# A change to a kernel

A Trainium2 kernel in Tile. Each change is traced through the code before it is run; then its result is given, and at the end why.

## The inputs

From the reference program:

~~~python
D_MODEL = 1024
BATCH = 1
SEQ = 256
DEPTH = 1
ATTN_HEADS = 6
ATTN_HEAD_DIM = 64
ATTN_WIDTH = ATTN_HEADS * ATTN_HEAD_DIM
MOBA_BLOCK = 256
MOBA_TOPK = 3
MOBA_QUERY_CHUNK = 64
SSD_HEADS = 6
SSD_HEAD_DIM = 64
SSD_WIDTH = SSD_HEADS * SSD_HEAD_DIM
SSD_GROUPS = 2
SSD_STATE = 128
SSD_CONV = 4
SSD_CHUNK = 128
XBC_WIDTH = SSD_WIDTH + 2 * SSD_GROUPS * SSD_STATE
POOL_WINDOWS = (2, 4, 8, 16)
POOL_GROUPS = len(POOL_WINDOWS)
POOL_GROUP_DIM = 64
POOL_WIDTH = POOL_GROUPS * POOL_GROUP_DIM
MIX_WIDTH = ATTN_WIDTH + SSD_WIDTH + POOL_WIDTH
IN_PROJ_WIDTH = 3 * ATTN_WIDTH + SSD_WIDTH + XBC_WIDTH + SSD_HEADS + POOL_WIDTH
FFN_HIDDEN = ((8 * D_MODEL // 3 + 255) // 256) * 256
NORM_EPS = 1e-6
NEG_INF = -1e30
CTX_LEN = 256
GRID_W = 64
N_HEADS = 8
HEAD_DIM = 64
D_ATTN = N_HEADS * 2 * HEAD_DIM
D_HYENA = D_MODEL
SHORT_CONV = 3
FILTER_EMB = 33
FILTER_ORDER = 64
DECAY_TARGET = 1e-2
FAST_DECAY_PCT = 0.3
SLOW_DECAY_PCT = 1.5
D_FF = 2816
ROPE_THETA = 10000.0
def setup_inputs(seed=0):
    out = dict(first_inputs(seed))
    for name, value in second_inputs(seed + 1).items():
        if name != "x":
            out[name + "_2"] = value
    return out
def setup_inputs(seed=0):
    import zlib
    import numpy as np
    out = dict(_drawn_inputs(seed))
    spreads = {}
    factors = {'conv_b': 3.688,
     'b_ada_2': 3.528,
     'norm_g_2': 4.758,
     'hy_conv_b_2': 8.0,
     'filt_b1_2': 6.502,
     'filt_b2_2': 5.885,
     'filt_b3_2': 4.794,
     'filt_freq_2': 8.0,
     'lambda_k1_2': 8.0,
     'subln_g_2': 8.0}
    for name, (base, spread) in spreads.items():
        noise = np.random.default_rng([zlib.crc32(name.encode()), seed]).standard_normal(out[name].shape)
        drawn = base * np.exp(spread * noise) if base else spread * noise
        out[name] = jnp.asarray(drawn.astype(out[name].dtype))
    for name, factor in factors.items():
        out[name] = (out[name] * factor).astype(out[name].dtype)
    return out
~~~

## The kernel

This version passes the check below. Parts that the changes do not touch are left out, as marked.

~~~python
import math
from contextlib import ExitStack
import numpy as np
import concourse.bass as bass
import concourse.tile as tile
import concourse.bacc as bacc
from concourse import mybir
from concourse.bass_utils import run_bass_kernel_spmd
F32 = mybir.dt.float32
F32R = mybir.dt.float32r
I32 = mybir.dt.int32
AF = mybir.ActivationFunctionType
OP = mybir.AluOpType
AX = mybir.AxisListType
T = 256
DM = 1024
HID1 = 2816
HID2 = 2816
# ... lines 19 to 25 left out
def groups_of(npairs, per):
    out = []
    i = 0
    while i < npairs:
        n = min(per, npairs - i)
        out.append((i, n))
# ... lines 32 to 40 left out
PARAMS = Cols()
for _name, _n in (("norm_ffn", 8), ("norm_g", 48), ("b_ada", 72),
# ... lines 43 to 49 left out
def rows(v):
    v = np.asarray(v).reshape(1, -1)
    return np.broadcast_to(v, (128, v.shape[1]))
def pad128(v):
    out = np.zeros((128, 1), np.float32)
    out[:v.shape[0], 0] = v
    return out
def kblocks(w):
    k, n = w.shape
    return w.reshape(k // 128, 128, n).transpose(1, 0, 2)
def chunked(w, width=CHUNK):
    k, n = w.shape
    return np.ascontiguousarray(
        w.reshape(k // 128, 128, n // width, width).transpose(2, 1, 0, 3))
def wide(w):
    k, n = w.shape
    return np.ascontiguousarray(
        w.reshape(2, k // 256, 128, n // 512, 512).transpose(3, 0, 2, 1, 4))
def down_groups(w, groups):
    return np.concatenate([wide(w[p0 * 256:(p0 + n) * 256]).reshape(-1) for p0, n in groups])
CAT_ORDER = (4, 5, 6, 7, 3, 0, 1, 2)
GRP1 = groups_of(HID1 // 256, 4)
GRP2 = groups_of(HID2 // 256, 4)
def const_tables():
# ... lines 74 to 83 left out
    for g, w in enumerate((2, 4, 8, 16)):
# ... lines 85 to 122 left out
    lo = math.log(1e-2) / 1.5
    hi = math.log(1e-2) / 0.3
    sd = np.arange(DM - 1, dtype=f32) / f32(DM - 1)
    deltas = np.concatenate([f32(lo) * (f32(1) - sd) + f32(hi) * sd, [f32(hi)]]).astype(f32)
    arg = (-tl[:, None] * np.abs(deltas)[None, :]).astype(f32)
    dec = np.exp(arg.astype(np.float64)).astype(f32)
    t["decay"] = dec[even_odd].reshape(2, 128, DM).transpose(1, 0, 2)
    return {k: np.ascontiguousarray(v.astype(np.float32)) for k, v in t.items()}
def prep(i):
    a = {}
    g = {k: np.asarray(v) for k, v in i.items()}
    a["x"] = g["x"].reshape(2, 128, DM)
    a["ctx"] = g["ctx_2"].reshape(2, 128, DM)
    a["gmix"] = np.ascontiguousarray(cols(g["norm_mix"]))
    a["gfin"] = g["norm_final"].reshape(1, DM)
    p = {
        "norm_ffn": cols(g["norm_ffn"]),
# ... lines 140 to 161 left out
    a["w_out"] = wide(g["w_out"][0].reshape(8, 128, DM)[list(CAT_ORDER)].reshape(DM, DM))
    a["w_gu"] = chunked(g["w_gate_up"][0])
    a["w_dn"] = down_groups(g["w_down"][0], GRP1)
    a["w_ada"] = np.ascontiguousarray(g["w_ada_2"][0].T.reshape(72, 128, DM))
    for s in range(2):
        a[f"w_fi{s}"] = chunked(g["w_ff_in_2"][0, s])
        a[f"w_fo{s}"] = down_groups(g["w_ff_out_2"][0, s], GRP2)
# ... lines 169 to 175 left out
    a["fw4"] = np.ascontiguousarray(np.concatenate([g["filt_w4_2"][0][:, :DM], g["filt_w4_2"][0][:, DM:]], axis=0))
    a.update(const_tables())
    return a
def body(ctx, tc, A, out, dbg=None):
    nc = tc.nc
    V, S, P, PE = nc.vector, nc.scalar, nc.gpsimd, nc.tensor
    dbg = dbg or {}
    cst = ctx.enter_context(tc.tile_pool(name="cst", bufs=1))
    wp = ctx.enter_context(tc.tile_pool(name="wp", bufs=1))
# ... lines 185 to 188 left out
    def view(t, shape):
        n = 1
        for d_ in shape[1:]:
            n *= d_
        v = t[0:shape[0], 0:n]
        if len(shape) == 3:
            v = v.rearrange("p (a b) -> p a b", a=shape[1])
        elif len(shape) == 4:
            v = v.rearrange("p (a b c) -> p a b c", a=shape[1], b=shape[2])
        elif len(shape) == 5:
            v = v.rearrange("p (a b c d) -> p a b c d", a=shape[1], b=shape[2], c=shape[3])
        return v
    def new(pool, cap, shape, dt, name, tag, bufs):
        return view(pool.tile([128, cap], dt, name=name, tag=tag, bufs=bufs), shape)
    def s8(name, shape, dt=F32):
        return new(big, 2048, shape, dt, name, "s8", NB8)
    def t2(name, shape, dt=F32):
# ... lines 206 to 213 stand in the diff
        return new(tmp, 16, shape, F32, name, "tiny", 16)
    def mm_ps(name, shape):
        return new(psp, 512, shape, F32, name, "mm", 4)
    def sm_ps(name, shape):
        return new(psp, 512, shape, F32, name, "sm", 4)
    def show(name, ap):
        if name in dbg:
            nc.sync.dma_start(dbg[name], ap)
    def f(ap):
        return ap.bitcast(F32)
    x = s8("x", [128, 2, DM])
    ident = cst.tile([128, 128], F32, name="ident")
    prm = cst.tile([128, PARAMS.n], F32, name="prm")
    gmix = cst.tile([128, 8], F32, name="gmix")
    for tb in range(2):
# ... lines 229 to 233 left out
    def pc(name, j=0, n=1):
        o, _ = PARAMS.at[name]
        return prm[:, o + j:o + j + n]
    ones = cst.tile([128, 128], F32, name="ones")
    V.memset(ones, 1.0)
    def split(src, hi, lo, eng=None):
        S.copy(hi, src)
        (eng or V).tensor_tensor(lo, src, f(hi), op=OP.subtract)
    def chunk(src, kb, w, eng=None, parts=2, apart=False):
        raw = new(wp, 2048, [128, kb, w], F32, "raw", "raw", 3)
        h0 = (kb + 1) // 2
        halves_ = ((0, h0), (h0, kb))
        if parts == 2:
            nc.sync.dma_start(raw, src)
        else:
            for a, b in halves_:
                nc.sync.dma_start(raw[:, a:b], src[:, a:b])
        his, los = [], []
        for (a, b), eng in zip(halves_, eng if isinstance(eng, tuple) else (eng, eng)):
            if not apart:
                hi = new(wp, 1024, [128, b - a, w], F32R, "whi", "whi", 4)
                lo = new(wp, 1024, [128, b - a, w], F32R, "wlo", "wlo", 4)
            elif a == 0:
                whole = [s8("wbig", [128, kb, w], F32R) for _ in range(2)]
            if apart:
                hi, lo = (t[:, a:b] for t in whole)
            n = 2 * (b - a) // parts
            for c in range(0, b - a, n):
                split(raw[:, a + c:a + c + n], hi[:, c:c + n], lo[:, c:c + n], eng)
            his.append(hi)
            los.append(lo)
        def get(k, c0, c1):
            i, kk = (0, k) if k < h0 else (1, k - h0)
            return his[i][:, kk, c0:c1], los[i][:, kk, c0:c1]
        return get
    def flat(name, off, kb, w=CHUNK):
        src = A[name]
# ... lines 271 to 274 left out
        PE.matmul(ps, wh, xh, start=first, stop=False)
        PE.matmul(ps, wh, xl, start=False, stop=False)
        return PE.matmul(ps, wl, xh, start=False, stop=last)
    def fm_block(ps, get, c0, hh, hl, ks):
        for n, k in enumerate(ks):
            mm = mm3(ps, get(k, c0, c0 + 128), (hh(k), hl(k)), n == 0, n == len(ks) - 1)
        return mm
    def fm_pair(items, hh, hl, ks):
        for n, k in enumerate(ks):
            for ps, get, c0 in items:
                mm3(ps, get(k, c0, c0 + 128), (hh(k), hl(k)), n == 0, n == len(ks) - 1)
    def tm_block(ps, get, w, hh, hl, tb, ks):
        t0 = tb * 128
        for n, k in enumerate(ks):
            wh, wl = get(k, 0, w)
            xh, xl = hh(k)[:, t0:t0 + 128], hl(k)[:, t0:t0 + 128]
            PE.matmul(ps, xh, wh, start=n == 0, stop=False)
            PE.matmul(ps, xh, wl, start=False, stop=False)
            PE.matmul(ps, xl, wh, start=False, stop=n == len(ks) - 1)
    def wide_part(ps, get, hh, hl, tb, k0, n, first, last):
        t0 = tb * 128
        for i in range(n):
            wh, wl = get(i, 0, 512)
            xh, xl = hh(k0 + i)[:, t0:t0 + 128], hl(k0 + i)[:, t0:t0 + 128]
# ... lines 299 to 301 left out
    def kb_of(t):
        return lambda k: t[:, k, :]
    def rsqrt(y, m, n):
# ... lines 305 to 308 left out
        for _ in range(3):
# ... lines 310 to 312 left out
    def sumsq(dst, src, eng=None):
        n = src.shape[-1]
        jk = new(tmp, 512, [128, n], F32, "jq", "t2", 6) if n <= 512 else wada("jq", [128, n])
        if eng is V:
# ... lines 317 to 319 left out
    def rstd(parts, scale=None):
        k = parts.shape[1]
        m = tiny("m", [128, k])
        mh = tiny("mh", [128, k])
        y = tiny("y", [128, k])
        h = tiny("h", [128, k])
        col = [slice(j, j + 1) for j in range(k)]
        if scale is None:
            for j, c in enumerate(col):
                V.tensor_scalar(m[:, c], parts[:, j, 0:1], parts[:, j, 1:2], EPS * DM, op0=OP.add, op1=OP.add)
        else:
            for j, c in enumerate(col):
                V.tensor_scalar(m[:, c], parts[:, j, 0:1], parts[:, j, 1:2], scale[:, c], op0=OP.add, op1=OP.mult)
            for j, c in enumerate(col):
                V.tensor_scalar(m[:, c], m[:, c], scale[:, c], EPS * DM, op0=OP.mult, op1=OP.add)
        V.tensor_scalar(y.bitcast(I32), m.bitcast(I32), -0.5, 1597463007.0 + 5 * 2 ** 23, op0=OP.mult, op1=OP.add)
        V.tensor_scalar(mh, m, -0.5 / DM, None, op0=OP.mult)
        for _ in range(3):
            for c in col:
                V.scalar_tensor_tensor(h[:, c], y[:, c], y[:, c], mh[:, c], op0=OP.mult, op1=OP.mult)
            for c in col:
                V.scalar_tensor_tensor(y[:, c], h[:, c], 1.5, y[:, c], op0=OP.add, op1=OP.mult)
        return y
    def by_token(src, r, share=()):
        xn = s8("xn", [128, 2, DM])
        for tb in range(2):
            for c in range(2):
                cs = slice(c * 512, c * 512 + 512)
                if tb == 1 and c in share:
                    V.tensor_scalar(xn[:, tb, cs], src[:, tb, cs], r[tb], None, op0=OP.mult)
# ... lines 350 to 358 stand in the diff
                V.tensor_scalar(xn[:, cs], src[:, cs], r, None, op0=OP.mult)
            else:
                S.activation(xn[:, cs], src[:, cs], AF.Copy, scale=r)
        return xn
    def halves(r):
        return [r[:, tb:tb + 1] for tb in range(2)]
    def turn(src, p, ps=None, tbs=(0, 1)):
        if ps is None:
            ps = sm_ps("tr", [128, 2, T])
        for i in range(2):
            b = 2 * p + i
            for tb in tbs:
                PE.transpose(ps[:, i, tb * 128:tb * 128 + 128], src[:, tb, b * 128:b * 128 + 128], ident)
        return ps
    def scaled(ps, p, gcol, shift, hi, lo):
        if shift is None:
            for i in range(2):
                S.activation(hi(2 * p + i), ps[:, i], AF.Copy, scale=gcol(2 * p + i))
                V.scalar_tensor_tensor(lo(2 * p + i), ps[:, i], gcol(2 * p + i), f(hi(2 * p + i)),
                                       op0=OP.mult, op1=OP.subtract)
            return
        t = t2("nt", [128, 2, T])
        for i in range(2):
            b = 2 * p + i
            S.activation(t[:, i], ps[:, i], AF.Identity, bias=shift(b), scale=gcol(b))
            V.tensor_copy(hi(b), t[:, i])
            V.tensor_tensor(lo(b), t[:, i], f(hi(b)), op=OP.subtract)
# ... lines 386 to 412 stand in the diff
        nc.sync.dma_start(dst, bass.AP(tensor=grows.tensor, offset=grows.offset + i * DM, ap=[[0, 128], [1, DM]]))
    def bcast_tok(r):
        ps = sm_ps("rb", [128, T])
        for j in range(2):
            b = t1("rbc", [128, 128])
            V.tensor_copy(b, r[:, j:j + 1].to_broadcast([128, 128]))
            PE.matmul(ps[:, j * 128:j * 128 + 128], b, ident, start=True, stop=True)
        return ps
    def pair_new(nm):
        return s8(nm + "h", [128, 8, T], F32R), s8(nm + "l", [128, 8, T], F32R)
    def wada(name, shape):
        return new(tmp, DM, shape, F32, name, "wada", 3)
    hh, hl = pair_new("hx")
    K8 = list(range(8))
    HH, HL = kb_of(hh), kb_of(hl)
    get0 = chunk(A["w_in"][0], 8, 256, parts=4)
# ... lines 429 to 431 left out
    for tb in range(2):
        for c in range(2):
            sumsq(sq0[:, tb, c:c + 1], x[:, tb, c * 512:c * 512 + 512], V if tb else None)
    r0 = rstd(sq0)
# ... lines 436 to 438 left out
    cc = s8("cc", [128, 2, DM])
    mod = cst.tile([128, 72], F32, name="mod")
    modc = cst.tile([128, 40], F32, name="modc")
    def ada(j0, j1):
        for c in range(j0, j1):
            w = wada("wada", [128, DM])
            nc.sync.dma_start(w, A["w_ada"][c])
            if c < 40:
                jk = wada("jk", [128, DM])
                V.scalar_tensor_tensor(jk, w, 1.0, cc[:, 1], op0=OP.mult, op1=OP.mult, accum_out=modc[:, c:c + 1])
            V.scalar_tensor_tensor(w, w, 1.0, cc[:, 0], op0=OP.mult, op1=OP.mult, accum_out=mod[:, c:c + 1])
    kscr = nc.dram_tensor("kscr", [128, 4, DM], F32, kind="Internal").ap()
    fs = cst.tile([128, 8], F32, name="fsum")
    def hyena_filter():
# ... lines 453 to 464 left out
        for l in range(3):
# ... lines 466 to 470 left out
            V.tensor_scalar(y, ps, pc(("fb1", "fb2", "fb3")[l])[0:M_], pc("ffreq")[0:M_], op0=OP.add, op1=OP.mult)
            n = t1("fn", [M_, T])
            V.tensor_scalar(n, y, 1.0 / (2 * math.pi), MAGIC, op0=OP.mult, op1=OP.add)
            V.tensor_scalar(n, n, MAGIC, None, op0=OP.subtract)
# ... lines 475 to 481 left out
        fwt = s8("fwt", [128, 2048])
        fw4 = fwt[:, 0:DM]
        tf = fwt[:, DM:DM + 512].rearrange("p (a b) -> p a b", a=4)
# ... lines 485 to 487 left out
        for hf in range(2):
            cs = slice(hf * 512, hf * 512 + 512)
            fsd = s8("fsd", [128, 2, 2, 512])
            fab = []
            for tb in range(2):
                dec = t2("dec", [128, 512])
# ... lines 494 to 498 left out
                a = t2("fa", [128, 512])
# ... lines 500 to 504 left out
                V.tensor_tensor(fsd[:, 1, tb], a, dec, op=OP.subtract)
# ... lines 506 to 508 left out
                fab.append(a)
# ... lines 510 to 518 left out
            fsds.append(fsd)
            yield
        for hf, fsd in enumerate(fsds):
            cs = slice(hf * 512, hf * 512 + 512)
            for i in range(2):
                parts = []
                for par in (i, 1 - i):
                    ps = sm_ps("ks", [128, 512])
                    PE.matmul(ps, tf[:, 2 * par + i], fsd[:, i, par], start=True, stop=True)
                    kt = t2("kt", [128, 512])
                    S.copy(kt, ps)
                    parts.append(kt)
                ks = t2("kt", [128, 512])
                P.tensor_tensor(ks, parts[0], parts[1], op=OP.add)
                P.tensor_tensor(parts[0], parts[0], parts[1], op=OP.subtract)
                for m, k_ in enumerate((ks, parts[0])):
                    nc.sync.dma_start(kscr[:, 2 * i + m, cs], k_)
                yield
    filt = hyena_filter()
    next(filt)
    xc = s8("xc", [128, 7, T])
    qk1 = s8("qk1", [128, 6, T])
    vz1 = s8("vz1", [128, 6 * T])
    v1 = vz1[:, 0:768].rearrange("p (b c) -> p b c", b=2)
    z1 = vz1[:, 768:1536].rearrange("p (b c) -> p b c", b=3)
    plm = s8("plm", [128, 3, 2, 16 + T])
# ... lines 545 to 547 left out
    def evac_win(ps, items):
        for j, (nm, i) in enumerate(items):
            src = ps[j]
            if nm == "xbc":
# ... lines 552 to 555 left out
                S.activation(t, src, AF.Identity, bias=pc("conv_b", i), scale=pc("conv_w", 3 * 7 + i))
                for k in range(3):
                    d = 3 - k
                    V.scalar_tensor_tensor(t[:, d:], src[:, :T - d], pc("conv_w", k * 7 + i), t[:, d:],
                                           op0=OP.mult, op1=OP.add)
                S.activation(xc[:, i], t, AF.Silu)
            elif nm == "q":
                V.scalar_tensor_tensor(qk1[:, i], src, 0.125, rb0, op0=OP.mult, op1=OP.mult)
            elif nm == "k":
                V.tensor_tensor(qk1[:, 3 + i], src, rb0, op=OP.mult)
            elif nm == "p":
# ... lines 567 to 571 left out
    def win_chunk(c):
        get = chunk(A["w_in"][c], 8, 256, (None, P if c in (1,2,3,4,5,6,7,8,) else None)) if c else get0
        if c == 0:
            ps = [mm_ps("win", [128, T]) for _ in range(2)]
            fm_pair([(ps[ob], get, ob * 128) for ob in range(2)], HH, HL, K8)
        else:
            ps = mm_ps("win", [128, 2, T])
            ps = [ps[:, ob] for ob in range(2)]
            for ob in range(2):
                mm = fm_block(ps[ob], get, ob * 128, HH, HL, K8)
            win_mm[c] = mm.ins
        evac_win(ps, WIN_BLOCKS[2 * c:2 * c + 2])
    def v_chunk(nm, w):
        getv = chunk(A[nm], 8, w, (None, P))
        ps = mm_ps("p" + nm, [128, 2, w])
        for tb in range(2):
            tm_block(ps[:, tb], getv, w, HH, HL, tb, K8)
# ... lines 589 to 597 left out
    next(filt)
    win_chunk(2)
    ps = v_chunk("w_v1", 134)
    nc.sync.dma_start(tri, A["tri"])
    nc.sync.dma_start(smask, A["smask"])
    for tb in range(2):
        S.activation(v1[:, tb, 256:384], ps[:, tb, 0:128], AF.Copy, scale=r0[:, tb:tb + 1])
        V.scalar_tensor_tensor(dtr[:, tb], ps[:, tb, 128:134], r0[:, tb:tb + 1], pc("dt_bias", 0, 6),
# ... lines 606 to 614 left out
    V.tensor_scalar(den, ab, 2.0, None, op0=OP.add)
    V.reciprocal(den, den)
    V.tensor_tensor(ab, ab, den, op=OP.mult)
    s2_ = tiny("s2", [128, 2, 6])
    V.tensor_tensor(s2_, ab, ab, op=OP.mult)
# ... lines 620 to 623 left out
    V.scalar_tensor_tensor(pol, pol, 2.0, ab, op0=OP.add, op1=OP.mult)
    dt = tiny("dt", [128, 2, 6])
    V.scalar_tensor_tensor(dt, dtr, 0.0, pol, op0=OP.max, op1=OP.add)
    dta = tiny("dta", [128, 2, 6])
    V.scalar_tensor_tensor(dta, dt, -1.0, bc6(al), op0=OP.mult, op1=OP.mult)
    ps = sm_ps("acu", [128, 2, 6])
# ... lines 630 to 634 left out
    ps = sm_ps("tot", [128, 6])
    PE.matmul(ps, ones, dta[:, 0], start=True, stop=True)
    dend = tiny("dend", [128, 6])
    V.tensor_tensor(dend, ps, acum[:, 0], op=OP.subtract)
    S.activation(dend, dend, AF.Exp)
    ssb = s8("ssb", [128, 2048])
# ... lines 641 to 645 left out
        ps = sm_ps("xT", [128, 6, 64])
# ... lines 647 to 650 left out
    ps = sm_ps("bT", [128, 2, 128])
# ... lines 652 to 655 left out
    ps = sm_ps("stt", [128, 6, 64])
# ... lines 657 to 660 left out
    ps = sm_ps("G", [128, 4, 128])
# ... lines 662 to 666 left out
    def ssd_decay(h):
# ... lines 668 to 673 left out
        M = t2("M", [128, 3, 128])
        S.activation(M[:, 2], psa[:, 1], AF.Exp)
        for c in range(2):
            V.scalar_tensor_tensor(M[:, c], psa[:, c], acum[:, c, h:h + 1], smask, op0=OP.subtract, op1=OP.add)
# ... lines 678 to 682 left out
    for b in range(3):
        psy = sm_ps("psy", [128, T])
        for hh_ in range(2):
# ... lines 686 to 689 left out
            M = Ms.pop(h)
# ... lines 691 to 693 left out
        V.scalar_tensor_tensor(xc[:, b], xc[:, b], pc("d_skip", b), psy, op0=OP.mult, op1=OP.add)
    next(filt)
    win_chunk(5)
    next(filt)
    csrc = A["cc"]
    nc.sync.dma_start(cc, bass.AP(tensor=csrc.tensor, offset=csrc.offset, ap=[[0, 128], [DM, 2], [1, DM]]))
# ... lines 700 to 714 left out
    ps = sm_ps("gst", [128, 2, 2])
    for tb in range(2):
# ... lines 717 to 723 left out
    for tb in range(2):
        RB = t2("RB", [128, 2, 192])
        V.tensor_copy(RB, r[:, tb, :, None].to_broadcast([128, 2, 192]))
        rbs.append(RB.rearrange("p a b -> p (a b)"))
    for b in range(3):
        ps = sm_ps("rbg", [128, T])
        for tb in range(2):
            PE.matmul(ps[:, tb * 128:tb * 128 + 128], rbs[tb][:, b * 128:b * 128 + 128], ident, start=True, stop=True)
        t = t1("nt", [128, T])
        V.scalar_tensor_tensor(t, ys[:, b], pc("ssd_norm", b), ps, op0=OP.mult, op1=OP.mult)
        split(t, ch[:, 3 + b], cl[:, 3 + b])
    pinv = t2("pinv", [128, 2, T])
# ... lines 736 to 742 left out
    P.tensor_tensor(A0[:, :, D], pl[:, :, D], pl[:, :, sh(1)], op=OP.add)
    P.tensor_tensor(A1[64:128, 0, D], A0[64:128, 0, D], A0[64:128, 0, sh(2)], op=OP.add)
    P.tensor_tensor(A1[:, 1, D], A0[:, 1, D], A0[:, 1, sh(2)], op=OP.add)
    P.tensor_copy(A1[0:64, 0, D], A0[0:64, 0, D])
    P.tensor_tensor(A0[:, 1, D], A1[:, 1, D], A1[:, 1, sh(4)], op=OP.add)
    P.tensor_tensor(A1[64:128, 1, D], A0[64:128, 1, D], A0[64:128, 1, sh(8)], op=OP.add)
    P.tensor_copy(A1[0:64, 1, D], A0[0:64, 1, D])
    P.tensor_tensor(A1[:, :, D], A1[:, :, D], pinv, op=OP.mult)
    P.tensor_tensor(A1[:, :, D], A1[:, :, D], pl[:, :, D], op=OP.subtract)
    for b in range(2):
        ps = sm_ps("pp", [128, T])
        PE.matmul(ps, pw[:, b], A1[:, b, D], start=True, stop=True)
        S.activation(ch[:, 6 + b], ps, AF.Copy, scale=pc("pool_scale", b))
        V.scalar_tensor_tensor(cl[:, 6 + b], ps, pc("pool_scale", b), f(ch[:, 6 + b]), op0=OP.mult, op1=OP.subtract)
    for c in (6, 7, 8):
        win_chunk(c)
    ps = v_chunk("w_v0", 256)
    for tb in range(2):
        S.activation(v1[:, tb, 0:256], ps[:, tb], AF.Copy, scale=r0[:, tb:tb + 1])
    def att_soft(h):
# ... lines 763 to 767 left out
        sm = t2("sm", [128, 3, 128])
        nm = tiny("nm", [128, 2])
        ssum = tiny("ssum", [128, 2])
        for i, (c0, c1) in enumerate(((1, 3), (0, 1))):
# ... lines 772 to 776 left out
        for i, (c0, c1) in enumerate(((1, 3), (0, 1))):
# ... lines 778 to 784 left out
    for b in range(3):
        po = sm_ps("po", [128, T])
        for hh_ in range(2):
# ... lines 788 to 791 left out
            next(filt, None)
            sm = Ps.pop(h)
# ... lines 794 to 796 left out
            PT = t2("PT", [128, 3, 128])
            S.copy(PT, pt)
            PE.matmul(po[o:o + 64, :], v1[:, 0, h * 64:h * 64 + 64], PT[:, 0:2].rearrange("p a c -> p (a c)"),
                      start=True, stop=False)
            PE.matmul(po[o:o + 64, 128:256], v1[:, 1, h * 64:h * 64 + 64], PT[:, 2], start=False, stop=True)
        split(po, ch[:, b], cl[:, b])
    show("cat_h", f(ch))
    show("cat_l", f(cl))
    CH, CL = (lambda i: ch[:, CAT_ORDER[i]]), (lambda i: cl[:, CAT_ORDER[i]])
    sq1 = tiny("sq1", [128, 2, 2])
    hh, hl = pair_new("hf")
    HFH, HFL = kb_of(hh), kb_of(hl)
    wps = {(c, tb): mm_ps("wo", [128, 512]) for c in range(2) for tb in range(2)}
    for c in range(2):
        get = chunk(A["w_out"][c, 0], 4, 512, P)
# ... lines 812 to 826 stand in the diff
            d = x[:, tb, c * 512:c * 512 + 512]
            V.tensor_tensor(d, d, wps[c, tb], op=OP.add)
            sumsq(sq1[:, tb, c:c + 1], d)
# ... lines 830 to 862 stand in the diff
        ga = chunk(A[wname][p], 8, 256)
        ua = chunk(A[wname][npairs + p], 8, 256)
        pg = [mm_ps("pg", [128, 512]) for _ in range(2)]
        pu = [mm_ps("pu", [128, 512]) for _ in range(2)]
        if p == 0:
            for s_ in (1, 0):
                cs = slice(s_ * T, s_ * T + T)
                SH, SL = (lambda k: jh(k)[:, cs]), (lambda k: jl(k)[:, cs])
                for ob in range(2):
                    fm_pair([(pg[ob][:, cs], ga, ob * 128), (pu[ob][:, cs], ua, ob * 128)], SH, SL, K8)
        else:
            for ps, get in ((pg, ga), (pu, ua)):
                for ob in range(2):
                    fm_block(ps[ob], get, ob * 128, jh, jl, K8)
        for ob in range(2):
            a = new(tmp, 512, [128, 512], F32, "sg", "sg", 2)
            S.activation(a, pg[ob], AF.Silu)
            ins = V.tensor_tensor(a, a, pu[ob], op=OP.mult)
            split(a, hid[q][:, 0, ob], hid[q][:, 1, ob])
        return ins
    def piece(wdn, off, n, c, half, eng=None):
        return chunk(flat(wdn, off + (2 * c + half) * n * 128 * 512, n, 512), n, 512, eng)
    def down(wdn, off, kb, streams, first, last, tail=False, eng=None, ahead={}):
        n = kb // 2
        def load(c, half, eng=None):
            return ahead.get((c, half)) or piece(wdn, off, n, c, half, eng)
        if tail:
            (h_, l_), sink = streams[0]
            ps = {(c, tb): mm_ps("pd", [128, 512]) for c in range(2) for tb in range(2)}
            for c in range(2):
                get = load(c, 0)
                for tb in range(2):
                    wide_part(ps[c, tb], get, h_, l_, tb, 0, n, True, False)
            gets = [load(c, 1) for c in range(2)]
            for tb in range(2):
                for c in range(2):
                    wide_part(ps[c, tb], gets[c], h_, l_, tb, n, n, False, True)
                    sink(ps[c, tb], c, tb, first, last)
            return
        for c in range(2):
            ps = {(i, tb): mm_ps("pd", [128, 512]) for i in range(len(streams)) for tb in range(2)}
            for half in range(2):
                get = load(c, half, eng if c == 1 else None)
                for i, ((h_, l_), sink) in enumerate(streams):
                    for tb in range(2):
# ... lines 908 to 919 stand in the diff
            acc = (lambda k: hid[k // 4][:, (k // 2) % 2, 0, k % 2], lambda k: hid[k // 4][:, (k // 2) % 2, 1, k % 2])
            last = gi == len(groups) - 1
            if last and hook:
                hook()
            down(wdn, off, 2 * n, [(acc, sink)], gi == 0, last, tail and last)
            off += 2 * n * 128 * DM
    ADA1 = (1, 1, 2, 1, 2, 1, 2, 1, 2, 1, 2)
    ADA2 = (5, 6, 6, 6, 6, 6, 6, 6, 6, 3, 0)
    acc_ = [0]
    def ada_next(n):
        j0, j1 = acc_[0], acc_[0] + n
        if n == 0:
            return
        ada(j0, j1)
        acc_[0] = j1
        V.tensor_tensor(mod[:, j0:j1], mod[:, j0:j1], pc("b_ada", j0, n), op=OP.add)
        if j0 < 40:
            j1 = min(j1, 40)
            V.tensor_tensor(modc[:, j0:j1], modc[:, j0:j1], pc("b_ada", j0, j1 - j0), op=OP.add)
    def a_col(nm, m_, sc_, g_):
        t = cst.tile([128, 8], F32, name=nm)
        V.scalar_tensor_tensor(t, m_[:, 8 * sc_:8 * sc_ + 8], 1.0, pc("norm_g", 8 * g_, 8), op0=OP.add, op1=OP.mult)
# ... lines 942 to 944 left out
    def g_col(nm, m_, k, g_, half):
        t = cst.tile([128, 8], F32, name=nm)
        V.scalar_tensor_tensor(t, m_[:, 8 * k:8 * k + 8], 0.5 if half else 1.0, pc("norm_g", 8 * g_, 8),
                               op0=OP.mult, op1=OP.mult)
        return t
    cx = s8("ctx", [128, 2, DM])
    for tb in range(2):
# ... lines 952 to 955 left out
    def ctx_norm():
        joint.extend(s8("j", [128, 4, 512], F32R) for _ in range(4))
        sq = tiny("sqc", [128, 2, 2])
        for tb in range(2):
            for c in range(2):
                sumsq(sq[:, tb, c:c + 1], cx[:, tb, c * 512:c * 512 + 512])
        to_features(by_token(cx, halves(rstd(sq))), a_col("Ac0", modc, 1, 0), sh_col(modc, 0), jpart(0, 1), jpart(1, 1))
    sq2, sq2g = tiny("sq2", [128, 2, 2]), tiny("sq2g", [128, 2, 2])
    fin = {}
    def sink1(ps, c, tb, first, last):
        cs = slice(c * 512, c * 512 + 512)
        d = x[:, tb, cs]
        V.tensor_tensor(d, d, ps, op=OP.add)
        if last:
            if not fin:
                fin["g"] = s8("gfin", [128, 2048])[:, 0:DM]
                src = A["gfin"]
                nc.sync.dma_start(fin["g"], bass.AP(tensor=src.tensor, offset=src.offset, ap=[[0, 128], [1, DM]]))
                fin["x"] = s8("xg", [128, 2, DM])
            g = fin["x"][:, tb, cs]
# ... lines 976 to 982 stand in the diff
    r1 = rstd(sq2)
    r12 = rstd(sq2g, r1)
    V.tensor_tensor(r12, r12, r1, op=OP.mult)
    to_features(by_token(xg, halves(r12), (0, 1)), a_col("Ax0", mod, 1, 0), sh_col(mod, 0), jpart(0, 0), jpart(1, 0))
    for tb in range(2):
        S.activation(x[:, tb], xg[:, tb], AF.Copy, scale=r1[:, tb:tb + 1])
    show("xs", x)
    def post_norm(acc, r, res, tb, to=None, sqn=None, eng=None):
        for c in range(2):
            cs = slice(c * 512, c * 512 + 512)
            d = res[:, tb, cs]
            V.scalar_tensor_tensor(d, acc[:, tb, cs], r, d, op0=OP.mult, op1=OP.add)
            if to is not None:
                nc.sync.dma_start(to[tb, :, cs], d)
            if sqn is not None:
# ... lines 998 to 1011 stand in the diff
        r = halves(rstd(sq))
        for tb in range(2):
            post_norm(acc, r[tb], res, tb, None, sqn)
        to_features(by_token(res, halves(rstd(sqn)), (0, 1)), acol, scol, kb_of(h_[0]), kb_of(h_[1]))
    def into_mixer(nm, acc, sq, res, m_):
        h_ = pair_new("hm" + nm)
        next_input(acc, sq, res, a_col("A2" + nm, m_, 4, 2), sh_col(m_, 3), h_)
        return h_
    def ff_stream(nm, row):
        acc = s8("fo" + nm, [128, 2, DM])
        sq = tiny("sqf", [128, 2, 2])
        def sink(ps, c, tb, first, last):
# ... lines 1024 to 1032 left out
        return acc, sq, sink
# ... lines 1034 to 1036 left out
    for gi, (p0, n) in enumerate(GRP2):
        last = gi == len(GRP2) - 1
        hid = [s8("hid", [128, 2, 2, 512], F32R) for _ in range(n)]
        for q in range(n):
            p = p0 + q
            ins = up_joint(lambda k: joint[k // 4][:, k % 4], lambda k: joint[2 + k // 4][:, k % 4],
                           "w_fi0", HID2 // 256, p, hid, q)
            with tc.issue_after(ins.ins):
                ada_next(ADA2[p])
                if p == 8:
                    grow.append(s8("grow", [128, 2, DM]))
                    row_of(grow[0][:, 0], g_col("cgx", mod, 2, 1, True), 0)
                    row_of(grow[0][:, 1], g_col("cgc", modc, 2, 1, True), 1)
        hids = [tuple((lambda k, i=i, s_=s_: hid[k // 2][:, i, k % 2, s_ * T:s_ * T + T]) for i in range(2))
                for s_ in range(2)]
        kb = 2 * n
        if not last:
            down("w_fo0", off, kb, [(hids[0], sx[2]), (hids[1], sc_[2])], gi == 0, False)
            off += kb * 128 * DM
            continue
# ... lines 1057 to 1059 left out
        down("w_fo0", off, kb, [(hids[1], sc_[2])], False, True, eng=P, ahead=ahead)
# ... lines 1061 to 1063 left out
    (hh, hl), (hch, hcl) = hx, hc
    HH, HL, CHH, CHL = kb_of(hh), kb_of(hl), kb_of(hch), kb_of(hcl)
# ... lines 1066 to 1075 left out
    V.tensor_scalar(nlam, nlam, LAM_INIT, None, op0=OP.subtract)
    sg = cst.tile([128, 128], F32, name="sg8")
    V.tensor_scalar(sg, pc("subln", 0, 128), 1.0 - LAM_INIT, None, op0=OP.mult)
    def rotate(dst, ps, scale, eng):
        w = wada("rot", [128, 2, 2, T])
        src, sw = w[:, 0], w[:, 1]
        if scale is None:
            S.copy(src, ps)
        else:
            S.mul(src, ps, scale)
        V.stream_shuffle(sw, src, [(i + 16) % 32 for i in range(32)])
        eng.tensor_tensor(sw, sw, rope[:, None, 1, :].to_broadcast([128, 2, T]), op=OP.mult)
        eng.tensor_tensor(src, src, rope[:, None, 0, :].to_broadcast([128, 2, T]), op=OP.mult)
        eng.tensor_tensor(dst, src, sw, op=OP.add)
    qf = s8("qf", [128, 8, T])
    for c in range(4):
        get = chunk(A["w_in2"][12 + c], 8, 256)
        ps = mm_ps("pq", [128, 2, T])
        for ob in range(2):
            fm_block(ps[:, ob], get, ob * 128, HH, HL, K8)
        rotate(qf[:, 2 * c:2 * c + 2], ps, 0.125, P)
    LOW, HIGH = slice(0, 64), slice(64, 128)
    def proj_kv(c):
        kk = s8("kk", [128, 2, 2, 2 * T], F32R)
        get = chunk(A["w_in2"][16 + c], 8, 256)
        def stack(src, c0):
            d0, d1 = kk[:, 0, :, c0:c0 + T], kk[:, 1, :, c0:c0 + T]
            S.copy(d0[LOW], src[LOW])
            V.tensor_tensor(d0[HIGH], src[LOW], f(d0[LOW]), op=OP.subtract)
            S.copy(d1[HIGH], src[HIGH])
            V.tensor_tensor(d1[LOW], src[HIGH], f(d1[HIGH]), op=OP.subtract)
        ps = mm_ps("pk", [128, 2, T])
        for ob in range(2):
            fm_block(ps[:, ob], get, ob * 128, HH, HL, K8)
        r_ = t2("kr", [128, 2, T])
        rotate(r_, ps, None, V)
        stack(r_, 0)
        ps = mm_ps("pkc", [128, 2, T])
        for ob in range(2):
            fm_block(ps[:, ob], get, ob * 128, CHH, CHL, K8)
        stack(ps, T)
        qq = s8("qq", [128, 2048], F32R)[:, 0:1536].rearrange("p (a b c) -> p a b c", a=3, b=2)
        src = qf[:, 2 * c:2 * c + 2]
# ... lines 1119 to 1122 left out
        V.tensor_tensor(qq[LOW, 2], src[LOW], f(qq[LOW, 0]), op=OP.subtract)
        V.tensor_tensor(qq[HIGH, 2], src[HIGH], f(qq[HIGH, 1]), op=OP.subtract)
        vv = wada("vc", [128, 2, 2, 256])
        get = chunk(A["w_in2"][20 + c], 8, 256)
        for i, (a, b) in enumerate(((HH, HL), (CHH, CHL))):
            ps = mm_ps("pv", [128, 2, 256])
            for tb in range(2):
                tm_block(ps[:, tb], get, 256, a, b, tb, K8)
# ... lines 1131 to 1133 left out
    def diff_soft(kk, qq, hh_, qb):
# ... lines 1135 to 1138 left out
        for mp in range(2):
# ... lines 1140 to 1144 left out
            e = t2("e", [128, 512])
            S.activation(e, sc, AF.Exp, bias=nm[:, mp:mp + 1], accum_out=sm2[:, mp:mp + 1])
            pts.append(e)
# ... lines 1148 to 1153 left out
    def flush(n):
        while len(waiting) > n:
            waiting.pop(0)()
    def heads(c, kk, qq, vv):
        ss = tiny("ss", [128, 4])
        o = t2("o", [128, 2, 2, 128])
        todo = [(h, qb) for h in range(2) for qb in range(2)]
        soft = {todo[0]: diff_soft(kk, qq, *todo[0])}
# ... lines 1162 to 1168 left out
        def finish():
            V.tensor_scalar(ss, ss, 1.0 / 128, EPS, op0=OP.mult, op1=OP.add)
            rr = tiny("rr", [128, 4])
            rsqrt(rr, ss, 4)
            ps = sm_ps("oT", [128, 2, T])
            for h, qb in todo:
                V.scalar_tensor_tensor(o[:, h, qb], o[:, h, qb], rr[:, 2 * h + qb:2 * h + qb + 1], sg,
                                       op0=OP.mult, op1=OP.mult)
                PE.transpose(ps[:, h, qb * 128:qb * 128 + 128], o[:, h, qb], ident)
            split(ps, oh[:, 2 * c:2 * c + 2], ol[:, 2 * c:2 * c + 2])
        for n, (h, qb) in enumerate(todo):
            if n + 1 < len(todo):
                soft[todo[n + 1]] = diff_soft(kk, qq, *todo[n + 1])
            p = soft.pop((h, qb))
# ... lines 1183 to 1188 left out
            waiting.append(lambda h=h, qb=qb, PT=PT: values(h, qb, PT))
        flush(LAG2)
        waiting.append(finish)
# ... lines 1192 to 1196 left out
    u = s8("u", [128, 8, T])
    x0 = s8("x0", [128, 8, T])
    def conv3(dst, src, blk):
        S.activation(dst, src, AF.Identity, bias=pc("hy_b", blk), scale=pc("hy_w", 24 + blk))
        V.scalar_tensor_tensor(dst[:, 1:], src[:, :T - 1], pc("hy_w", blk), dst[:, 1:], op0=OP.mult, op1=OP.add)
        V.scalar_tensor_tensor(dst[:, :T - 1], src[:, 1:], pc("hy_w", 48 + blk), dst[:, :T - 1],
                               op0=OP.mult, op1=OP.add)
    def hy_chunk(c):
        get = chunk(A["w_in2"][c], 8, 256)
        ps = mm_ps("pz", [128, 2, T])
        for ob in range(2):
            fm_block(ps[:, ob], get, ob * 128, HH, HL, K8)
        return ps
    for c in range(4):
        ps = hy_chunk(4 + c)
        for ob in range(2):
            conv3(u[:, 2 * c + ob], ps[:, ob], 8 + 2 * c + ob)
        ps = hy_chunk(8 + c)
        v_ = t2("hv", [128, 2, T])
        for ob in range(2):
            conv3(v_[:, ob], ps[:, ob], 16 + 2 * c + ob)
        V.tensor_tensor(u[:, 2 * c:2 * c + 2], u[:, 2 * c:2 * c + 2], v_, op=OP.mult)
    tb8 = wada("tb8", [128, DM])
# ... lines 1220 to 1225 left out
    def conv_time(qc):
        ps = sm_ps("uTp", [128, 2, 2, 128])
# ... lines 1228 to 1230 left out
        uTs[qc] = t2("uT", [128, 2, 256])
        S.copy(uTs[qc].rearrange("p a (b c) -> p a b c", b=2), ps)
        for blk in (2 * qc, 2 * qc + 1):
            P.tensor_scalar(u[:, blk], u[:, blk], pc("hy_bias", blk), None, op0=OP.mult)
    def conv_freq(qc):
        uT = uTs.pop(qc)
# ... lines 1237 to 1243 left out
        ta = t2("ta", [128, 2, 256])
        S.copy(ta, pa)
        wsp = s8("wsp", [128, 2, 4, 256]).rearrange("p x (a b) c -> p x a b c", a=2)
        w, sp = wsp[:, 0], wsp[:, 1]
        for m, op in enumerate((OP.add, OP.subtract)):
            V.tensor_tensor(w[:, :, m], ta, pb, op=op)
        tb_ = t2("tb", [128, 2, 256])
        tc_ = t2("tc", [128, 2, 256])
        V.tensor_tensor(ta, w[:, 0], KA, op=OP.mult)
        P.tensor_tensor(tb_, w[:, 1], KB, op=OP.mult)
        V.tensor_tensor(ta, ta, tb_, op=OP.subtract)
        P.tensor_tensor(tc_, w[:, 0], KB, op=OP.mult)
        V.tensor_tensor(tb_, w[:, 1], KA, op=OP.mult)
        V.tensor_tensor(tb_, tb_, tc_, op=OP.add)
        for i, y in enumerate((ta, tb_)):
            for m, op in ((i, OP.add), (1 - i, OP.subtract)):
                V.tensor_tensor(sp[:, m, i], y[:, 0], y[:, 1], op=op)
        sps[qc] = sp
    def conv_back(qc):
        sp = sps.pop(qc)
        for c in range(2):
# ... lines 1265 to 1274 left out
            split(t, yh[:, blk], yl[:, blk])
    STAGES = {0: ((0, 0), ), 1: ((1, 0), ), 3: ((2, 0), (0, 1), ), 4: ((1, 1), ), 6: ((2, 1), (0, 2), ), 7: ((1, 2), ), 9: ((2, 2), (0, 3), ), 10: ((1, 3), ), 12: ((2, 3), )}
    done = [0]
    def between():
        for stage, qc in STAGES.get(done[0], ()):
            (conv_time, conv_freq, conv_back)[stage](qc)
        done[0] += 1
    for c in range(4):
        ps = hy_chunk(c)
        for ob in range(2):
            conv3(x0[:, 2 * c + ob], ps[:, ob], 2 * c + ob)
# ... lines 1286 to 1290 left out
    def gate(nm, base):
        th = s8(nm, [128, 8, T])
        for c in range(4):
            get = chunk(A["w_in2"][base + c], 8, 256)
            ps = mm_ps("pgt", [128, 2, T])
            for ob in range(2):
                fm_block(ps[:, ob], get, ob * 128, HH, HL, K8)
            S.activation(th[:, 2 * c:2 * c + 2], ps, AF.Tanh, scale=0.5)
# ... lines 1299 to 1301 left out
    for c in range(4):
        get = chunk(A["w_da"][c], 8, 256)
        ps = mm_ps("pda", [128, 2, T])
        for ob in range(2):
            fm_block(ps[:, ob], get, ob * 128, kb_of(oh), kb_of(ol), K8)
        d = thd[:, 2 * c:2 * c + 2]
        V.scalar_tensor_tensor(d, d, 1.0, ps, op0=OP.add, op1=OP.mult)
# ... lines 1309 to 1313 left out
    rows_ = s8("rows", [128, 2, DM])
# ... lines 1315 to 1317 left out
    for c in range(4):
        get = chunk(A["w_hy"][c], 8, 256)
        ps = mm_ps("phy", [128, 2, T])
        for ob in range(2):
            fm_block(ps[:, ob], get, ob * 128, kb_of(yh), kb_of(yl), K8)
        d = th[1][:, 2 * c:2 * c + 2]
        V.scalar_tensor_tensor(d, d, 1.0, ps, op0=OP.add, op1=OP.mult)
        V.tensor_tensor(d, d, th[0][:, 2 * c:2 * c + 2], op=OP.add)
        S.mul(mh_[:, 2 * c:2 * c + 2], d, 0.5)
        V.scalar_tensor_tensor(ml_[:, 2 * c:2 * c + 2], d, 0.5, f(mh_[:, 2 * c:2 * c + 2]),
                               op0=OP.mult, op1=OP.subtract)
    MH, ML = kb_of(mh_), kb_of(ml_)
    yo = s8("yo", [128, 2, DM])
    sqy = tiny("sqy", [128, 2, 2])
    gets = {(c, half): chunk(A["w_o"][c, half], 4, 512, None, 2, c == 1) for c in range(2) for half in range(2)}
    hh, hl = pair_new("h1")
    prep, stage = next_block(yo, sqy, x, a_col("Ax4", mod, 7, 4), sh_col(mod, 6), (hh, hl))
    for tb in range(2):
        for c in range(2):
            cs = slice(c * 512, c * 512 + 512)
            ps = mm_ps("pwo", [128, 512])
            for half in range(2):
                wide_part(ps, gets[c, half], MH, ML, tb, 4 * half, 4, half == 0, half == 1)
            sumsq(sqy[:, tb, c:c + 1], ps)
            V.tensor_tensor(yo[:, tb, cs], ps, mrow[:, cs], op=OP.mult)
        if tb == 0:
# ... lines 1344 to 1350 stand in the diff
def kernel(**inputs):
    arrays = prep(inputs)
    nc = bacc.Bacc("TRN2", target_bir_lowering=False, num_devices=1)
    A = {}
    feed = {}
    for k, v in arrays.items():
        nm = "in_" + k + "_dram"
        A[k] = nc.dram_tensor(nm, v.shape, F32, kind="ExternalInput").ap()
        feed[nm] = v
    out = nc.dram_tensor("out_0_dram", (2, 128, DM), F32, kind="ExternalOutput").ap()
    with tile.TileContext(nc) as tc, ExitStack() as ctx:
        body(ctx, tc, A, out)
    r = run_bass_kernel_spmd(nc, [feed], core_ids=[0])
    return np.asarray(r.results[0]["out_0_dram"]).reshape(1, T, DM)
~~~

## The check

Each version is built for the chip and then run in the instruction-level simulator with its race detector on. The run must end, and the outputs must be finite and agree with the reference within bounds. A version can fail by a data race, a semaphore race, a deadlock, NaN or inf, wrong values, a read of memory that it has not written, or a refusal by the build. The simulator fills memory that was never written with NaN and refuses most reads of bytes that still belong to an earlier tile. Tile gives a tile its slot at its first write; tiles of one tag take their slots in the order in which the code first writes them, while other ready work may be reordered; a deadlock over slots is found when the kernel is built.

## Change 1, to the kernel above

~~~diff
--- before.py
+++ after.py
@@ -206,8 +206,6 @@
         return new(tmp, 512, shape, dt, name, "t2", 6)
     def t1(name, shape, dt=F32):
         return new(tmp, 256, shape, dt, name, "t1", 6)
-    def t1024(name, shape):
-        return s8(name, [128, 2048])[:, 0:DM]
     def stat_acc(name):
         return new(tmp, 256, [128, T], F32, name, "stat", 1)
     def tiny(name, shape):
@@ -350,9 +348,8 @@
                 else:
                     S.activation(xn[:, tb, cs], src[:, tb, cs], AF.Copy, scale=r[tb])
         return xn
-    EV = ()
-    def token_block(src, r, share):
-        xn = t1024("xn", [128, DM])
+    EV = (3,)
+    def token_block(xn, src, r, share):
         for c in range(2):
             cs = slice(c * 512, c * 512 + 512)
             if c in share:
@@ -386,27 +383,30 @@
     def to_features(src, gcol, shift, hi, lo):
         for p in range(4):
             scaled(turn(src, p), p, gcol, shift, hi, lo)
-    def block_features(src, tb, gcol, shift, hi, lo):
+    def block_features(src, tb, gcol, shift, hi, lo, fill=None):
         ts = slice(tb * 128, tb * 128 + 128)
+        fill = fill or (lambda i: None)
+        fill(0)
         for q in range(2):
             ps = sm_ps("tr", [128, 4, 128])
             for i in range(4):
                 b = 4 * q + i
                 PE.transpose(ps[:, i], src[:, b * 128:b * 128 + 128], ident)
-            t = None if shift is None else t2("nt", [128, 4, 128])
+            t = t2("nt", [128, 4, 128])
             for i in range(4):
                 b = 4 * q + i
-                if shift is None:
-                    S.activation(hi(b)[:, ts], ps[:, i], AF.Copy, scale=gcol(b))
-                    V.scalar_tensor_tensor(lo(b)[:, ts], ps[:, i], gcol(b), f(hi(b)[:, ts]),
-                                           op0=OP.mult, op1=OP.subtract)
-                    continue
                 if i in EV:
-                    V.tensor_scalar(t[:, i], ps[:, i], gcol(b), shift(b), op0=OP.mult, op1=OP.add)
+                    if shift is None:
+                        V.tensor_scalar(t[:, i], ps[:, i], gcol(b), None, op0=OP.mult)
+                    else:
+                        V.tensor_scalar(t[:, i], ps[:, i], gcol(b), shift(b), op0=OP.mult, op1=OP.add)
+                elif shift is None:
+                    S.activation(t[:, i], ps[:, i], AF.Copy, scale=gcol(b))
                 else:
                     S.activation(t[:, i], ps[:, i], AF.Identity, bias=shift(b), scale=gcol(b))
                 V.tensor_copy(hi(b)[:, ts], t[:, i])
                 V.tensor_tensor(lo(b)[:, ts], t[:, i], f(hi(b)[:, ts]), op=OP.subtract)
+            fill(1 + q)
     grows = nc.dram_tensor("grows", [4, DM], F32, kind="Internal").ap()
     def row_of(dst, col, i):
         nc.sync.dma_start(bass.AP(tensor=grows.tensor, offset=grows.offset + i * DM, ap=[[1, 128], [128, 8]]), col)
@@ -812,15 +812,14 @@
         for tb in range(2):
             wide_part(wps[c, tb], get, CH, CL, tb, 0, 4, True, False)
     gets = [chunk(A["w_out"][c, 1], 4, 512, P) for c in range(2)]
-    xns = {}
+    xns = s8("xn", [128, 2, DM])
     def prep(tb):
-        xns[tb] = token_block(x[:, tb], rstd(sq1[:, tb:tb + 1]), (1,))
+        token_block(xns[:, tb], x[:, tb], rstd(sq1[:, tb:tb + 1]), (1,))
     def stage_ffn(tb):
         if tb:
             prep(tb)
-        for _ in range((3,1)[tb]):
-            next(filt, None)
-        block_features(xns[tb], tb, lambda b: pc("norm_ffn", b), None, HFH, HFL)
+        block_features(xns[:, tb], tb, lambda b: pc("norm_ffn", b), None, HFH, HFL,
+                       lambda i: [next(filt, None) for _ in range(((0,0,1), (1,1,1))[tb][i])])
     for tb in range(2):
         for c in range(2):
             wide_part(wps[c, tb], gets[c], CH, CL, tb, 4, 4, False, True)
@@ -830,33 +829,41 @@
         if tb == 0:
             prep(0)
     show("x1", x)
-    def up_single(h_, wname, npairs, p, hid, q, eng, stage):
-        SH, SL = h_
-        if p == 0:
-            stage(0)
-        ga = chunk(A[wname][p], 8, 256, eng if p == 0 else None)
-        ua = chunk(A[wname][npairs + p], 8, 256, eng if p == 0 else None)
-        pg = mm_ps("pg", [128, 2, T])
-        pu = mm_ps("pu", [128, 2, T])
-        if p == 0:
-            for tb in range(2):
-                if tb:
-                    stage(1)
-                for ps, get in ((pg, ga), (pu, ua)):
-                    tm_block(ps[:, tb], get, 256, SH, SL, tb, K8)
-        else:
-            for ps, get in ((pg, ga), (pu, ua)):
-                for ob in range(2):
-                    fm_block(ps[:, ob], get, ob * 128, SH, SL, K8)
+    def gated(pg, pu):
         a = new(tmp, 512, [128, 2, T], F32, "sg", "sg", 2)
         S.activation(a, pg, AF.Silu)
-        ins = V.tensor_tensor(a, a, pu, op=OP.mult)
-        if p == 0:
+        return a, V.tensor_tensor(a, a, pu, op=OP.mult)
+    def up_first(h_, wname, npairs, hid, stage, eng, big_):
+        todo = []
+        for q, (bg, bu) in enumerate(big_):
+            if q == 0:
+                stage(0)
+            todo.append((mm_ps("pg", [128, 2, T]), chunk(A[wname][q], 8, 256, eng, 2, bg)))
+            todo.append((mm_ps("pu", [128, 2, T]), chunk(A[wname][npairs + q], 8, 256, eng, 2, bu)))
+        for tb in range(2):
+            if tb:
+                stage(1)
+            for ps, get in todo:
+                tm_block(ps[:, tb], get, 256, *h_, tb, K8)
+        def finish(q):
+            a, _ = gated(todo[2 * q][0], todo[2 * q + 1][0])
             ps = sm_ps("hT", [128, 2, T])
             for tb in range(2):
                 for ob in range(2):
                     PE.transpose(ps[:, ob, tb * 128:tb * 128 + 128], a[:, tb, ob * 128:ob * 128 + 128], ident)
-            a = ps
+            split(ps, hid[q // 2][:, q % 2, 0], hid[q // 2][:, q % 2, 1])
+        return finish
+    def up_single(h_, wname, npairs, p, hid, q, before):
+        SH, SL = h_
+        ga = chunk(A[wname][p], 8, 256)
+        ua = chunk(A[wname][npairs + p], 8, 256)
+        pg = mm_ps("pg", [128, 2, T])
+        pu = mm_ps("pu", [128, 2, T])
+        for ps, get in ((pg, ga), (pu, ua)):
+            for ob in range(2):
+                fm_block(ps[:, ob], get, ob * 128, SH, SL, K8)
+            before()
+        a, ins = gated(pg, pu)
         split(a, hid[q // 2][:, q % 2, 0], hid[q // 2][:, q % 2, 1])
         return ins
     def up_joint(jh, jl, wname, npairs, p, hid, q):
@@ -908,12 +915,21 @@
                         wide_part(ps[i, tb], get, h_, l_, tb, half * n, n, half == 0, half == 1)
                         if half:
                             sink(ps[i, tb], c, tb, first, last)
-    def ffn_single(h_, wup, wdn, npairs, groups, sink, stage, each=None, hook=None, tail=False, eng=None):
+    def ffn_single(h_, wup, wdn, npairs, groups, sink, stage, big_, each=None, hook=None, tail=False, eng=None):
         off = 0
+        left = []
+        def before():
+            if left:
+                left.pop(0)()
         for gi, (p0, n) in enumerate(groups):
             hid = [s8("hid", [128, 2, 2, 2, T], F32R) for _ in range((n + 1) // 2)]
             for q in range(n):
-                ins = up_single(h_, wup, npairs, p0 + q, hid, q, eng, stage)
+                if p0 + q == 0:
+                    finish = up_first(h_, wup, npairs, hid, stage, eng, big_)
+                    left = [lambda q=q: finish(q) for q in range(len(big_))]
+                if p0 + q < len(big_):
+                    continue
+                ins = up_single(h_, wup, npairs, p0 + q, hid, q, before)
                 if each:
                     with tc.issue_after(ins.ins):
                         each(p0 + q)
@@ -976,7 +992,7 @@
             V.tensor_tensor(g, d, fin["g"][:, cs], op=OP.mult)
             sumsq(sq2[:, tb, c:c + 1], d)
             sumsq(sq2g[:, tb, c:c + 1], g)
-    ffn_single((HFH, HFL), "w_gu", "w_dn", HID1 // 256, GRP1, sink1, stage_ffn,
+    ffn_single((HFH, HFL), "w_gu", "w_dn", HID1 // 256, GRP1, sink1, stage_ffn, ((False, False), ),
                each=lambda p: ada_next(ADA1[p]), hook=ctx_norm)
     show("x2", x)
     xg = fin["x"]
@@ -998,14 +1014,14 @@
                 sumsq(sqn[:, tb, c:c + 1], d, eng)
     def next_block(acc, sq, res, acol, scol, h_):
         sqn = tiny("sqn", [128, 2, 2])
-        xn = {}
+        xn = s8("xn", [128, 2, DM])
         def prep(tb):
             post_norm(acc, rstd(sq[:, tb:tb + 1]), res, tb, None, sqn, (V, None)[tb])
-            xn[tb] = token_block(res[:, tb], rstd(sqn[:, tb:tb + 1]), (0,))
+            token_block(xn[:, tb], res[:, tb], rstd(sqn[:, tb:tb + 1]), (0,))
         def stage(tb):
             if tb:
                 prep(tb)
-            block_features(xn[tb], tb, acol, scol, kb_of(h_[0]), kb_of(h_[1]))
+            block_features(xn[:, tb], tb, acol, scol, kb_of(h_[0]), kb_of(h_[1]))
         return prep, stage
     def next_input(acc, sq, res, acol, scol, h_):
         sqn = tiny("sqn", [128, 2, 2])
@@ -1344,7 +1360,7 @@
             prep(0)
     show("xs2", x)
     acc, sq, sink = ff_stream("x", lambda: frow)
-    ffn_single((kb_of(hh), kb_of(hl)), "w_fi1", "w_fo1", HID2 // 256, GRP2, sink, stage, tail=True, eng=P)
+    ffn_single((kb_of(hh), kb_of(hl)), "w_fi1", "w_fo1", HID2 // 256, GRP2, sink, stage, ((False, False), (True, True), ), tail=True, eng=P)
     r = [rstd(sq[:, tb:tb + 1]) for tb in range(2)]
     for tb in range(2):
         post_norm(acc, r[tb], x, tb, out)
~~~

### Trace

1. The diff in order.
- `t1024` goes; its two "s8" tiles per use become one s8 `xn` of [128, 2, DM].
- `EV` becomes `(3,)`: VectorE evacuates i == 3.
- `token_block` takes `xn` as its destination.
- `block_features` gets `fill`, always goes through `t` (tag "t2"), and handles `shift is None` in both branches.
- `prep`/`stage_ffn` spread the `next(filt, None)` calls over fills.
- `up_single` loses its p == 0 branch. `gated`, `up_first` and `before` are new, on tags "mm" (4), "sm" (4), "sg" (2), "whi"/"wlo" (4) and s8 "wbig".
- `ffn_single` gets `big_`, `left` and a `continue`.
- The two callers pass `big_` of length 1 and length 2.
- `next_block` uses one `xn`.

2. `xn` and `token_block`. It writes `xn[:, cs]` for c = 0, 1 on the slice `xns[:, tb]`, 1024 columns. `block_features` receives that slice and reads `src[:, b*128:...]` for b = 0..7, which is 1024 columns. `prep(0)` writes half 0 before `stage(0)` reads it, and `prep(1)` runs inside `stage(1)`. Every byte read is written first, and the s8 demand drops by one tile.

3. `block_features` operands. `V.tensor_scalar(t[:, i], ps[:, i], gcol(b), None, op0=OP.mult)` has one PSUM input, an SBUF pointer scalar and an SBUF output. The form with a shift has two fp32 pointer scalars of the same dtype. The slot `i == 3` is read by VectorE from the bank that ScalarE reads for i = 0..2. Is that a bank collision? `ps` is one tile, and Tile serializes two engines on one bank of a tensor. It closes there.

4. Filter steps. Old counts were 3 then 1, four in all. New counts are (0,0,1) and (1,1,1), again four. A fill runs after a `tr` tile's four evacuations are traced, so no "sm" tile stays open across it. The printed tail of the filter takes `ks` and `kt` tiles and releases them within a step. The total of steps agrees.

5. `up_first`, PSUM. With `big_` of length 1 there are 2 "mm" tiles; with length 2 there are 4, exactly the tag's count. Within a bank, `tm_block(ps[:, 0], ...)` finishes its group before `tm_block(ps[:, 1], ...)` begins with `start=True`. The Trainium skill on PSUM says `first_mm` clears bits and not data, so the finished half survives. The call `tm_block(ps[:, tb], get, 256, *h_, tb, K8)` matches (ps, get, w, hh, hl, tb, ks).

6. Weights. q == 0 takes two "whi" and two "wlo" per chunk, so all 4 of each. In the second call q == 1 has `(True, True)` and takes four s8 "wbig". Each `whole` pair is made at a == 0 and sliced for both halves. Printed live s8 tiles there are x, yo, h1h, h1l, xn and rows, plus 4 wbig, so 10. NB8's value is left out; the joint block holds joint 4, hid 4, two `fo`, x, ctx and cc, which is already 13. No squeeze shows on the printed lines.

7. Slots at p == 2 in the second call. The new `pg` needs an "mm" slot while four are held by `todo`. Is there a cycle, since `finish(0)` is traced only after this `fm_block`? `finish(0)` starts with `S.activation(a, pg, AF.Silu)` on the old `pg`, which depends only on the `tm_block` matmuls and an empty "sg" slot. It is ready work and may go ahead, which frees the slot. `pu` of p == 2 comes after `finish(0)` in code order, and p == 3 follows `finish(1)`. "sg" runs a0, a1, a2; a0 is freed by the hT transposes, which do not need the new `pg`. No cycle is forced.

8. `finish` shapes. `a` is [128, tb, 256]; the transpose of `a[:, tb, ob*128:...]` goes to `ps[:, ob, tb*128:...]`, and `split` writes `hid[q // 2][:, q % 2, 0]`, which is [128, 2, T]. `left` holds 1 or 2 closures, and the first `up_single` calls `before()` twice, so hid of q = 0 and q = 1 is written before `down` reads it.

9. `ffn_single` loop, first call, group (0, 4). q = 0: `p0 + q == 0`, so `up_first` runs and `left` is set. Then `if p0 + q < len(big_): continue` is 0 < 1, so the trip ends there. The lines below it, `if each:` / `each(p0 + q)`, are not reached. In the version before, `each(0)` ran on this trip. q = 1 reaches `each(1)`; a middle trip, p = 5, reaches `each(5)`; the last is `each(10)`.

10. What `each(0)` did: `ada_next(ADA1[0])` with ADA1[0] = 1. `ada_next` takes `j0 = acc_[0]`, a running count, so no later call makes up the missing one. ADA1 = (1,1,2,1,2,1,2,1,2,1,2) sums to 16; without its first entry the sum is 15. ADA2 = (5, eight 6s less none, 3, 0) sums to 5 + 48 + 3 = 56. Before, 16 + 56 = 72, exactly the width of `mod`; this also shows that no unseen call supplies a column, for one more would index `A["w_ada"]` past 72. Now the count ends at 71.

11. Who reads the missing columns? In the last group, `hook()` runs after p = 10 and calls `ctx_norm`, with `a_col("Ac0", modc, 1, 0)`. That reads `m_[:, 8:16]`, while `ada` has written only columns 0..14 of `modc`. Column 15 is written later, by ADA2[0]. `modc` and `mod` come from `cst.tile` and the printed code gives them no memset; each column is written only through `accum_out` and the bias add. So column 15 is read with nothing ever written there.

12. The same goes on: `a_col("Ax0", mod, 1, 0)` reads `mod[:, 8:16]` with column 15 missing. At the end `mod[:, 71]` is never written at all. Outside a `For_i` loop, Tile's tracking orders a read after earlier traced writes only; here the write is traced later, so no wait can repair it.

13. Second call: `each` is None there, so its `continue` skips nothing else. `down` and `off` are unchanged by it.

14. Weighing. The slot questions in steps 6 and 7 rest on ready work and do not lead to a failure on the printed lines. The skipped `each(0)` is certain on every schedule: column 15 of `modc` is read at the `Ac0` scale before any write. The memory there would hold the simulator's NaN fill, so NaN is the close alternative label; the fault itself is the read of unwritten bytes. The forecast is a failure by a read of memory never written.

Verdict before the run: it reads memory that it has not written, or goes out of bounds (chance of passing: 4 in 100).

### Result

The version read memory that it had not written, or went out of bounds.

~~~text
RuntimeError: Attempt to read data for sbuf tensor modc_176 (id: 32) accessed memory that's partially uninitialized
~~~

## Trying a fix

Steps 9 to 11 found this fault. The message's `modc_176` is the `modc` tile, and "partially uninitialized" is its column 15: `continue` skips `each(0)`, so `Ac0` reads columns 8 to 15 with only 0 to 14 written. The repair is to make that call on the skipped trip.

~~~diff
--- before.py
+++ after.py
@@ -929,4 +929,6 @@
                     left = [lambda q=q: finish(q) for q in range(len(big_))]
                 if p0 + q < len(big_):
+                    if each:
+                        each(p0 + q)
                     continue
                 ins = up_single(h_, wup, npairs, p0 + q, hid, q, before)
~~~

The skipped trip now calls `ada_next(1)`, so sixteen columns stand before `ctx_norm`, and the total with `ADA2` returns to 72. The call comes after `up_first` and uses only "wada" tiles, `cc`, `mod` and `modc`; none of its operands waits for `finish(0)`. It lacks the queue edge of `issue_after`, which carries no data. The main remaining risk is a fault hidden later, such as s8 slots taken by "wbig" in the second call; the printed tiles there stay near thirteen. Chance of passing: 89 in 100.

The patched version passed the check.

The pass confirms that sixteen columns stand before the hook and that the rest of the change builds and ends; it was not run on a chip. The patch cures the fault and keeps the whole change, giving up only the `issue_after` edge for `each(0)`. The forecast's "uses only "wada" tiles, `cc`, `mod` and `modc`" is false: `pc("b_ada", j0, n)` also reads `prm`, and the DMA reads `A["w_ada"]`. Its "near thirteen" is step 6's count for the joint block; for the second call step 6 counts ten. The printed second call passes no `each`, so nothing needs mending there.

## Why change 1 failed

The rule is that every byte whose value is used must be written before the first instruction that reads it, and that, outside a `For_i` loop, a wait which Tile adds by its tracking can order a read only after writes traced before it. The first half comes from the check's text, the second from Tile's tracking of accesses as they are traced. Before the change each trip of the loop reached `each`, so the running count `acc_[0]` stood at 16 when `ctx_norm` was traced; that protected these lines.

The code shows leftover bytes entering the context scale for feature block 7, so its values would be harmed (not run).

The trace in hindsight. Steps 9 to 11 decided it, and their sums recount to 16, 15, 56 and 72.

Step 4 is false in "A fill runs after a `tr` tile's four evacuations are traced": `fill(0)` runs before any `tr` tile of its call, and for tb == 1 it advances the filter once. The conclusion that no `tr` tile stays open across a fill holds.

Step 6 rested on NB8, which is left out. The patched version keeps `(True, True)`, `EV = (3,)` and the fill counts and passes, so the slot doubts of steps 6 and 7 are settled for it, the second call's execution included.

Step 12's further faults, column 15 of `mod` at `Ax0` and the unwritten `mod[:, 71]`, are gone with the count back at 72.

To carry over. When a change moves a loop's first trip into a helper and skips it with `continue`, list every statement below the `continue`, and check whether a callback there advances a running count that a later read depends on.
